# A change to a kernel

A Trainium2 kernel in raw Bass. Each change is traced through the code before it is run; then its result is given, and at the end why.

## The inputs

From the reference program:

~~~python
D_MODEL = 1024
BATCH = 1
SEQ = 1024
DEPTH = 2
DEC_BATCH = 1
DEC_SEQ = 32
PAST_LEN = 256
CHUNK = 64
Q_BLOCK = 128
N_A = (DEPTH + 1) // 2
N_B = DEPTH - N_A
PLE_DIM = 256
EPS = 1e-6
NEG = -1e30
H_A = 16
Q_RANK = 512
KV_RANK = 256
QK_NOPE = 64
QK_ROPE = 32
V_DIM = 64
ROPE_THETA = 10000.0
MLA_SCALE = (QK_NOPE + QK_ROPE) ** -0.5
H_B = 16
KV_H_B = 4
HD_B = 64
G_B = H_B // KV_H_B
FOX_SCALE = HD_B ** -0.5
FORGET_BIAS = 3.0
D_FF = ((8 * D_MODEL + 3 * 256 - 1) // (3 * 256)) * 256
kernel_name = "yoco_mla_fox_streaming_step"
_drawn_inputs = setup_inputs
def setup_inputs(seed: int = 0) -> dict:
    key = jax.random.key(seed)
    ks = iter(jax.random.split(key, 48))
    def nrm(shape, scale=1.0):
        return scale * jax.random.normal(next(ks), shape, jnp.float32)
    def gain(shape):
        return 1.0 + 0.05 * nrm(shape)
    d = D_MODEL
    return {
        "x_prompt": nrm((BATCH, SEQ, d)),
        "x_sample": nrm((DEC_BATCH, DEC_SEQ, d)),
        "p_prompt": nrm((DEPTH, BATCH, SEQ, PLE_DIM)),
        "p_sample": nrm((DEPTH, DEC_BATCH, DEC_SEQ, PLE_DIM)),
        "cache_ckv": nrm((N_A, DEC_BATCH, PAST_LEN, KV_RANK)),
        "cache_kr": nrm((N_A, DEC_BATCH, PAST_LEN, QK_ROPE)),
        "cache_k": nrm((DEC_BATCH, PAST_LEN, KV_H_B, HD_B)),
        "cache_v": nrm((DEC_BATCH, PAST_LEN, KV_H_B, HD_B)),
        "cache_logf": jax.nn.log_sigmoid(FORGET_BIAS + nrm((DEC_BATCH, PAST_LEN, H_B))),
        "w_dq": nrm((N_A, d, Q_RANK), d ** -0.5),
        "g_q": gain((N_A, Q_RANK)),
        "w_uq": nrm((N_A, Q_RANK, H_A * (QK_NOPE + QK_ROPE)), Q_RANK ** -0.5),
        "w_dkv": nrm((N_A, d, KV_RANK + QK_ROPE), d ** -0.5),
        "g_kv": gain((N_A, KV_RANK)),
        "w_uk": nrm((N_A, KV_RANK, H_A, QK_NOPE), KV_RANK ** -0.5),
        "w_uv": nrm((N_A, KV_RANK, H_A, V_DIM), KV_RANK ** -0.5),
        "w_oa": nrm((N_A, H_A * V_DIM, d), (H_A * V_DIM) ** -0.5),
        "g_shared": gain((d,)),
        "w_kb": nrm((d, KV_H_B * HD_B), d ** -0.5),
        "w_vb": nrm((d, KV_H_B * HD_B), d ** -0.5),
        "w_f": nrm((d, H_B), d ** -0.5),
        "b_f": FORGET_BIAS + 0.5 * nrm((H_B,)),
        "w_qb": nrm((N_B, d, H_B * HD_B), d ** -0.5),
        "w_ob": nrm((N_B, H_B * HD_B, d), (H_B * HD_B) ** -0.5),
        "g_mix_pre": gain((DEPTH, d)),
        "g_mix_post": gain((DEPTH, d)),
        "g_ffn_pre": gain((DEPTH, d)),
        "g_ffn_post": gain((DEPTH, d)),
        "w_gate": nrm((DEPTH, d, D_FF), d ** -0.5),
        "w_up": nrm((DEPTH, d, D_FF), d ** -0.5),
        "w_down": nrm((DEPTH, D_FF, d), D_FF ** -0.5),
        "w_ple": nrm((DEPTH, PLE_DIM, d), PLE_DIM ** -0.5),
        "g_ple_gate": gain((DEPTH, d)),
        "w_ple_gate": nrm((DEPTH, d, d), d ** -0.5),
        "g_ple_post": gain((DEPTH, d)),
    }
def setup_inputs(seed=0):
    import zlib
    import numpy as np
    out = dict(_drawn_inputs(seed))
    spreads = {}
    factors = {'g_ple_gate': 4.271}
    for name, (base, spread) in spreads.items():
        noise = np.random.default_rng([zlib.crc32(name.encode()), seed]).standard_normal(out[name].shape)
        drawn = base * np.exp(spread * noise) if base else spread * noise
        out[name] = __import__('jax').numpy.asarray(drawn.astype(out[name].dtype))
    for name, factor in factors.items():
        out[name] = (out[name] * factor).astype(out[name].dtype)
    return out
~~~

## The kernel

This version passes the check below. Parts that the changes do not touch are left out, as marked.

~~~python
from contextlib import ExitStack
import concourse.bass as bass
from concourse import mybir
F32 = mybir.dt.float32
F32R = mybir.dt.float32r
ACT = mybir.ActivationFunctionType
ALU = mybir.AluOpType
AX = mybir.AxisListType
P = 128
D = 1024
KD = D // P
SEQ, DEC, PAST = 1024, 32, 256
T = SEQ + DEC
TK = T + PAST
NB = 3
TB = T // NB
KB = 4
TKB = TK // KB
KT = (TK + P - 1) // P
H = 16
Q_RANK, KV_RANK, NOPE, ROPE, VD = 512, 256, 64, 32, 64
KVH, HD = 4, 64
PLE = 256
F = 2816
NF = F // P
EPS = 1e-6
NEG = -1e30
FOX_SCALE = HD ** -0.5
UW = 1024
LIN = [("dq", 4, "mix_pre0"), ("dkv", 2, "mix_pre0"), ("kr", 1, "mix_pre0"), ("uk", 2, None),
# ... lines 31 to 34 left out
GAINS = ["mix_pre0", "q", "mix_post0", "ffn_pre0", "ffn_post0", "ple_gate0", "ple_post0", "shared",
         "shared_v", "shared_v2", "mix_pre1", "mix_post1", "ffn_pre1", "ffn_post1", "ple_gate1",
         "ple_post1", "kv", "bf"]
GAIN_AT = {name: 8 * i for i, name in enumerate(GAINS)}
def unit_places():
    first, used, gained = {}, {}, {}
    at, use, gain = 0, [0, 0, 0], [0, 0, 0]
    for name, n, g in LIN:
        first[name], used[name], gained[name] = at, list(use), list(gain)
        at += n
        for u in range(n):
            s = u % 3 if name.startswith("ffn") else u % 2
            use[s] += 1
            if g is not None and s < 2:
                gain[s] += 1
    return first, used, gained, at
UNIT0, USED, GAINED, UNITS = unit_places()
GROUPS = [("dq", 12), ("dkv", 6), ("kr", 3), ("uk", 8 * KB), ("uv", 2 * KT), ("uq", 48), ("oa", 24),
          ("pe0", 24), ("pg0", 24), ("kb", 6), ("wf", 3), ("vb", 9), ("qb", 24), ("ob", 24),
          ("pe1", 24), ("pg1", 24)]
GROUP0 = {}
_at = 0
for _n, _c in GROUPS:
    GROUP0[_n] = _at
    _at += _c
LBANKS = 6
CHAIN = [("post", 0), ("post", 1), ("pre", 0), ("post", 2), ("pre", 1), ("pre", 2)]
NORMS = ([("s0", "pre", b) for b in range(NB)] + [("s1", "q", b) for b in range(NB)]
         + [("s1", "kv", b) for b in range(NB)]
         + [(s, k, b) for s in ("s2", "s3", "s4", "s5", "s6") for k, b in CHAIN]
         + [("s7", "post", b) for b in range(NB)])
NORM_AT = {n: i for i, n in enumerate(NORMS)}
POST_GAIN = {"s2": "mix_post0", "s3": "ffn_post0", "s4": "ple_post0", "s5": "mix_post1",
             "s6": "ffn_post1", "s7": "ple_post1"}
ORDER = [7, 0, 6, 1, 5, 4, 2, 8, 3]
STEPS = len(ORDER)
PAIR = 2 * STEPS
T_LAG = 3
PV_LAG, OUT_LAG = 2, 3
CHUNKS = []
for _s in range(PAIR):
    _i = ORDER[_s % STEPS]
    _n = 3 if _i == 8 else _i + 1
    CHUNKS += [(_s, _i, _k, min(4, _n - _k)) for _k in range(0, _n, 4)]
HC = len(CHUNKS) // 2
OUT_AFTER = {4: 0, 8: 1, 3: 2}
def chunk(c):
    s, i, k0, n = CHUNKS[c % (2 * HC)]
    last = k0 + n == (3 if i == 8 else i + 1)
    return s + c // (2 * HC) * PAIR, i, k0, n, last
def chunks_of(s):
    at = s // PAIR * 2 * HC
    return [at + c for c, x in enumerate(CHUNKS) if x[0] == s % PAIR]
D_AT = [16 + (9 * d) // 2 for d in range(24)]
PER_UNIT = {"dq": 3, "dkv": 3, "kr": 3, "uk": 4 * KB, "uv": KT, "uq": 6, "oa": 3, "pe0": 12, "pg0": 3,
            "kb": 3, "wf": 3, "vb": 9, "qb": 3, "ob": 3, "pe1": 12, "pg1": 3}
def group_after(name, slot, j):
    if name == "vb":
        return GROUP0[name] + 9
    return j * (2 * PER_UNIT[name]) + (GROUP0[name] + PER_UNIT[name] * (slot + 1))
HI_COUNT = [sum(n[1] != "post" for n in NORMS[:k + 1]) for k in range(len(NORMS))]
def build_program(nc, io):
    with ExitStack() as ctx:
        base = (nc.sbuf_base + 31) // 32 * 32
        end = nc.sbuf_usable_end
        def at(name, shape, dt, offset):
            n = 4
            for x in shape[1:]:
                n *= x
            n = (n + 31) // 32 * 32
            assert base + offset + n <= end, (name, base + offset + n - end)
            return nc.alloc_sbuf_tensor_at(name, shape, dt, offset=base + offset), offset + n
        res, o = at("residual", [P, KD, T], F32, 0)
        n_off = o
# ... lines 109 to 118 left out
        NGC = 8 * len(GAINS)
# ... lines 120 to 124 left out
        ident, o = at("ident", [P, P], F32, o)
# ... lines 126 to 133 left out
        assert o <= top
        cc, o = at("cached_latent", [P, 2, PAST], F32, scr + 4 * (2 * KD * TB + 4 * TB))
        krf, o = at("rope_key", [ROPE, T], F32, o)
        assert o <= top
# ... lines 138 to 141 left out
        praw, o = at("ple_raw", [P, 2, T], F32, scr)
        ph, o = at("ple_hi", [P, 2, T], F32R, o)
        pl, o = at("ple_lo", [P, 2, T], F32R, o)
        gt, o = at("gate", [P, 2, TB], F32, o)
        assert o <= top
        yo = scr - 4 * KD * T
        fz, o = at("forget_z", [H, T], F32, yo)
        fe, o = at("forget_e", [H, T], F32, o)
        fu, o = at("forget_u", [H, T], F32, o)
        fl, o = at("forget_l", [H, T], F32, o)
        flog, o = at("forget_log", [H, TK], F32, o)
        fcum, o = at("forget_cum", [H, TK], F32, o)
        qh, o = at("q_hi", [P, 2, T], F32R, attn_off)
        ql, o = at("q_lo", [P, 2, T], F32R, o)
        kh, o = at("k_hi", [P, 2, TK], F32R, o)
        kl, o = at("k_lo", [P, 2, TK], F32R, o)
        vh, o = at("v_hi", [P, 2, KT, VD], F32R, o)
        vl, o = at("v_lo", [P, 2, KT, VD], F32R, o)
        pr, o = at("probs", [P, 3, SEQ], F32, o)
        pth, o = at("probs_t_hi", [P, 2, 4, P], F32R, o)
        ptl, o = at("probs_t_lo", [P, 2, 4, P], F32R, o)
        nmx, o = at("neg_max", [P, 2], F32, o)
        rsum, o = at("row_sum", [P, 2], F32, o)
        rinv, o = at("row_inv", [P, 2], F32, o)
        assert o <= top
        rawoff = attn_off - 3 * UW * 4
        qraw, o = at("q_raw", [P, T], F32, rawoff)
        kraw, o = at("k_raw", [P, TK], F32, o)
        vraw, o = at("v_raw", [P, KT, VD], F32, o)
        assert o == attn_off
        ps = ctx.enter_context(nc.psum_tensor("ps", [P, 8, 512], F32))
        def sem(name):
            return ctx.enter_context(nc.semaphore(name))
        const_in = sem("const_in")
        ones_set = sem("ones_set")
        const_r = sem("const_r")
        x_in = [sem(f"x_in{b}") for b in range(NB)]
        w_raw = [sem(f"w_raw{s}") for s in range(3)]
        w_gain = [sem(f"w_gain{s}") for s in range(2)]
        w_hi = [sem(f"w_hi{s}") for s in range(3)]
        w_rdy = [sem(f"w_rdy{s}") for s in range(3)]
        lin_rd = sem("lin_rd")
# ... lines 184 to 201 left out
        at_kr, at_fix = sem("at_kr"), sem("at_fixed_rows")
        at_s, at_t, at_pv = sem("at_scores"), sem("at_turned"), sem("at_pv")
        at_nm, at_r, at_p, at_lo, at_olo = (sem("at_negmax"), sem("at_rinv"), sem("at_probs"),
                                            sem("at_pt_lo"), sem("at_o_lo"))
        at_e, at_hi, at_ohi = sem("at_exp"), sem("at_pt_hi"), sem("at_o_hi")
        fences = {e: sem(f"fence_{e}") for e in ("pe", "act", "dve", "pool", "sp")}
        def fence(eng, me, n):
            eng.drain().then_inc(fences[me], 1)
            for e, s in fences.items():
                if e != me:
                    eng.wait_ge(s, n)
        def bank(g):
            return g % LBANKS
        kA, vA, qA, qB, nck = io["kA"], io["vA"], io["qA"], io["qB"], io["nck"]
        def turned(c, buf):
            _, i, _, n, _ = chunk(c)
            v = ps[:, 4 + c % 2, :].rearrange("p (t q) -> p t q", q=P)
            if i < 8:
                return [(buf[:, c % 2, 0:n, :], v[:, 0:n, :])]
            return [(buf[:, c % 2, 0:2, 0:DEC], v[:, 0:2, 0:DEC]), (buf[0:DEC, c % 2, 2, 0:DEC], v[0:DEC, 2, 0:DEC])]
        def out_part(c, i, buf):
            _, tile, _, _, last = chunk(c)
            hp = c // HC
            rows = slice(64 * (hp % 2), 64 * (hp % 2) + 64)
            pair = i + (-1 if c < 0 else 0)
            part = OUT_AFTER[tile]
            cols, src = ((slice(512, SEQ), ps[0:VD, 7, :]), (slice(SEQ, T), ps[0:VD, 7, 0:DEC]),
                         (slice(0, 512), ps[0:VD, 6, :]))[part]
            return buf[rows, pair, cols], src, 3 * hp + part + 1
        def is_out(c):
            return chunk(c)[4] and chunk(c)[1] in OUT_AFTER
        block = ctx.enter_context(nc.Block())
        @block.sync
        def _(sp):
            def load_unit(name, slot, use, unit):
                if not (isinstance(use, int) and use == 0):
                    sp.wait_ge(w_rdy[slot], use)
                sp.dma_start(wraw[:, slot, :], io["units"][unit]).then_inc(w_raw[slot], 16)
            def lin_load(name, j):
                load_unit(name, j % 2, USED[name][j % 2] + j // 2, UNIT0[name] + j)
            def lin_load_pair(name, i):
                for s in range(2):
                    load_unit(name, s, i + USED[name][s], i * 2 + (UNIT0[name] + s))
            sp.dma_start(gains[:], io["gains"]).then_inc(const_in, 16)
            sp.dma_start(ident[:], io["ident"]).then_inc(const_in, 16)
            for b in range(NB):
                sp.dma_start(res[:, :, b * TB:(b + 1) * TB], io["xT"][:, :, b * TB:(b + 1) * TB]).then_inc(x_in[b], 16)
                if b == 0:
# ... lines 250 to 255 left out
            lin_load("dq", 3)
            for name in ("dkv", "kr"):
                for j in range(dict((n, c) for n, c, _ in LIN)[name]):
                    lin_load(name, j)
# ... lines 260 to 266 left out
            sp.dma_start(cs[:], io["cs"]).then_inc(tab_in, 16)
            def store(slot, dst, src, waits, count=1):
                for s, v in waits:
                    sp.wait_ge(s, v)
                sp.dma_start(dst, src).then_inc(st_out[slot], 16)
            for m in range(8):
                if m < 2:
# ... lines 274 to 296 left out
            def attn_loads(layer, h, first):
                if not first:
                    sp.wait_ge(at_split, h + layer * H)
                n = 0
                if layer == 0:
                    sp.dma_start(qraw[:], qA[h]).then_inc(at_raw, 16)
                    sp.dma_start(kraw[0:NOPE, :], io["kA_h"][h]).then_inc(at_raw, 16)
                    sp.dma_start(vraw[:, 0:KT - 1, :], io["vA_full"][h]).then_inc(at_raw, 16)
                    sp.dma_start(vraw[0:TK % P, KT - 1, :], io["vA_last"][h]).then_inc(at_raw, 16)
                else:
                    sp.dma_start(qraw[0:HD, :], qB[h]).then_inc(at_raw, 16)
                    sp.dma_start(kraw[HD:HD + 1, :], nck[h]).then_inc(at_raw, 16)
            def attn_loads_kv(kv):
                sp.dma_start(kraw[0:HD, 0:T], io["kT_h"][kv]).then_inc(at_raw, 16)
                sp.dma_start(kraw[0:HD, T:TK], io["ckT"][kv]).then_inc(at_raw, 16)
                sp.dma_start(vraw[:, 0:8, :], io["v_full"][kv]).then_inc(at_raw, 16)
                sp.dma_start(vraw[0:DEC, 8, :], io["v_new"][kv]).then_inc(at_raw, 16)
                sp.dma_start(vraw[DEC:P, 8, :], io["cv0"][kv]).then_inc(at_raw, 16)
                sp.dma_start(vraw[:, 9, :], io["cv1"][kv]).then_inc(at_raw, 16)
                sp.dma_start(vraw[0:DEC, 10, :], io["cv2"][kv]).then_inc(at_raw, 16)
            for r in range(2):
                rows = slice(NOPE + r * ROPE, NOPE + (r + 1) * ROPE)
# ... lines 319 to 386 left out
        def _(pool):
            LAST = {}
            def split(slot, use, gain, gained=None, free=None):
                raw = wraw[:, slot, :]
                pool.wait_ge(w_raw[slot], use * 16 + 16)
                if gain is not None:
                    g = gains[:, GAIN_AT[gain]:GAIN_AT[gain] + 8].unsqueeze(2).to_broadcast((P, 8, P))
                    raw8 = raw.rearrange("p (k m) -> p k m", k=8)
                    pool.tensor_tensor(raw8, raw8, g, ALU.mult).then_inc(w_gain[slot], 1)
                    pool.wait_ge(w_gain[slot], gained + 1)
                if free is not None:
                    pool.wait_ge(*free)
                pool.tensor_tensor(wh[:, slot, :], raw, ones[:, 0:1].to_broadcast((P, UW)), ALU.mult).then_inc(w_hi[slot], 1)
                pool.wait_ge(w_hi[slot], use + 1)
                pool.tensor_tensor(wl[:, slot, :], raw, wh[:, slot, :].bitcast(F32), ALU.subtract).then_inc(w_rdy[slot], 1)
            def lin_split(name, j, gain):
                s = j % 2
                split(s, USED[name][s] + j // 2, gain, GAINED[name][s] + j // 2, LAST.get(s))
                LAST[s] = (lin_rd, group_after(name, s, j // 2))
            def lin_split_loop(name, gain, n=4):
                for s in range(2):
                    split(s, USED[name][s], gain, GAINED[name][s], LAST.get(s))
                with pool.Fori(1, n) as i:
                    for s in range(2):
                        split(s, i + USED[name][s], gain, i + GAINED[name][s],
                              (lin_rd, (i - 1) * (2 * PER_UNIT[name]) + group_after(name, s, 0)))
                for s in range(2):
                    LAST[s] = (lin_rd, group_after(name, s, n - 1))
            def attn_split(layer, parity, h, first):
                pool.wait_ge(at_raw, h * 64 + 64 if layer == 0 else h * 144 + (16 * 4 * H - 144 * H + 144))
                if not first:
                    pool.wait_ge(at_pv, h * HC - HC)
                krows = NOPE if layer == 0 else HD + 1
                qrows = P if layer == 0 else HD
# ... lines 421 to 473 left out
                def tile(f, down_free):
                    split(0, f + (u[0] + 1), gain, f + (g[0] + 1), (fg_rd, f * 3 + (3 * f0 + 3)))
                    split(2, f + u[2], None, None, down_free)
                    split(1, f + (u[1] + 1), gain, f + (g[1] + 1), (fu_rd, f * 3 + (3 * f0 + 3)))
# ... lines 478 to 508 left out
        def _(pe):
            def three(out, ah, al, bh, bl, first, last):
                nc.tensor.matmul(out, ah, bh, start=first, stop=False)
                nc.tensor.matmul(out, ah, bl, start=False, stop=False)
                return nc.tensor.matmul(out, al, bh, start=False, stop=last)
            def wcols(slot, c0, n):
                return wh[:, slot, c0:c0 + n], wl[:, slot, c0:c0 + n]
            def bank_free(g):
                if not isinstance(g, int) or g >= LBANKS:
                    pe.wait_ge(lin_ev, g - (LBANKS - 1))
            def lin_unit(g0, b0, slot, use, xh, xl, K, heads, M, blocks, first_waits=()):
                pe.wait_ge(w_rdy[slot], use + 1)
                n = 0
                for m in range(heads):
                    for b, (c, w) in enumerate(blocks):
                        if m == 0 and first_waits:
                            for s, v in first_waits[b]:
                                pe.wait_ge(s, v)
# ... lines 527 to 533 left out
            TBL = [(b * TB, TB) for b in range(NB)]
            def lin_static(name, xh, xl, K=8, heads=1, M=P, blocks=TBL, waits=()):
                n = {nm: c for nm, c, _ in LIN}[name]
                per = heads * len(blocks)
                for j in range(n):
                    g = GROUP0[name] + j * per
                    lin_unit(g, g, j % 2, USED[name][j % 2] + j // 2, xh, xl, K, heads, M, blocks,
                             waits if j == 0 else ())
            def lin_loop(name, xh, xl, K=8, heads=1, waits=()):
                per = heads * NB
                for b in waits:
                    for s, v in b:
                        pe.wait_ge(s, v)
                with pe.Fori(0, 4) as i:
                    for s in range(2):
                        g = GROUP0[name] + s * per
                        lin_unit(i * (2 * per) + g, g, s, i + USED[name][s], xh, xl, K, heads, P, TBL)
            def norm(key, K):
                k = NORM_AT[key]
                pe.wait_ge(n_sq, k + 1)
                if k:
                    pe.wait_ge(n_rt, k)
                for j in range(K):
                    mm = nc.tensor.matmul(ps[:, 7, 0:TB], ones[:], sq[:, k % 2, j, :], start=(j == 0), stop=(j == K - 1))
                mm.then_inc(n_mm, 1)
            def norm_chain(s):
                for kind, b in CHAIN:
                    norm((s, kind, b), KD)
            def n_ready(s, kind="pre"):
                return [[(n_done, NORM_AT[s, kind, b] + 1)] for b in range(NB)]
# ... lines 564 to 567 left out
            lin_static("dkv", nh, nl)
            lin_static("kr", nh, nl, M=2 * ROPE)
            for kind, K in (("q", 4), ("kv", 2)):
                for b in range(NB):
                    norm(("s1", kind, b), K)
            fence(pe, "pe", 1)
            KBL = [(b * TKB, TKB) for b in range(KB)]
            lin_static("uk", cvh, cvl, K=2, heads=4, blocks=KBL)
            for half in range(2):
                pe.wait_ge(w_rdy[half], USED["uv"][half] + 1)
                for kt in range(KT):
                    g = GROUP0["uv"] + half * KT + kt
                    rows = min(P, TK - kt * P)
                    bank_free(g)
                    for k in range(2):
                        c = slice(kt * P, kt * P + rows)
                        bh, bl = wcols(half, k * 512, 512)
                        mm = three(ps[0:rows, bank(g), :], cvh[:, k, c], cvl[:, k, c], bh, bl, k == 0, k == 1)
                    mm.then_inc(lin_rd, 1)
            lin_loop("uq", nh, nl, K=4, heads=2)
            fence(pe, "pe", 2)
            def attn_pe(layer):
                rows = P if layer == 0 else HD + 1
                base_n = layer * H * STEPS
                def scores(pair_no, s, first):
                    hp, i = s // STEPS, ORDER[s % STEPS]
                    if s % STEPS == 0:
                        pe.wait_ge(at_split, pair_no * 2 + (layer * H + hp + 1))
                    if not (first and s < 2):
                        pe.wait_ge(at_e, pair_no * PAIR + (base_n + s - 1))
                    qc = slice(i * P, i * P + (P if i < 8 else DEC))
                    M = P if i < 8 else DEC
                    k0, k1 = (0, (i + 1) * P) if i < 8 else (SEQ, TK)
                    buf = 2 * (s % 2)
                    masked = i < 8 or layer == 1
                    nb = 0
                    c = k0
                    while c < k1:
                        w = min(512, k1 - c)
                        out = ps[0:M, buf + nb, 0:w]
                        dg = masked and (c + w == k1 if i < 8 else c == k0)
                        mm = three(out, qh[0:rows, hp, qc], ql[0:rows, hp, qc], kh[0:rows, hp, c:c + w],
                                   kl[0:rows, hp, c:c + w], True, not dg)
                        if dg:
                            dc = w - P if i < 8 else 0
                            mm = nc.tensor.matmul(ps[0:M, buf + nb, dc:dc + M], ident_r[0:M, 0:M],
                                                  mask_r[0:M, layer, 0:M], start=False, stop=True)
                        c += w
                        nb += 1
                    mm.then_inc(at_s, 1)
                base_c = layer * H * HC
                def turn_waits(i, c, first):
                    s, _, k0, _, _ = chunk(c)
                    if k0 == 0:
                        pe.wait_ge(at_p, i * PAIR + (base_n + s + 1))
                    if not (first and c < 2):
                        pe.wait_ge(at_lo, i * (2 * HC) + (base_c + c - 1))
                def turn(i, c, first):
                    s, tile, k0, n, _ = chunk(c)
                    M = P if tile < 8 else DEC
                    if tile < 8:
                        turn_waits(i, c, first)
                    for j in range(n):
                        kt = k0 + j
                        kr = P if (tile < 8 or kt < 2) else DEC
                        mm = nc.tensor.transpose(ps[0:kr, 4 + c % 2, j * P:j * P + M],
                                                 pr[0:M, s % 3, kt * P:kt * P + kr], ident[0:M, 0:M])
                    mm.then_inc(at_t, 1)
                def pv(i, c, first):
                    _, tile, k0, n, last = chunk(c)
                    hp = c // HC
                    if k0 == 0:
                        need = {7: 3 * hp - 1, 0: 3 * hp, 8: 3 * hp + 1}.get(tile)
                        if need is not None and not (first and need <= 0):
                            pe.wait_ge(at_olo, i * 6 + (3 * layer * H + need))
                    pe.wait_ge(at_lo, i * (2 * HC) + (base_c + c + 1))
                    M = P if tile < 8 else DEC
                    if tile < 8:
                        out = ps[0:VD, 6 + tile // 4, (tile % 4) * P:(tile % 4 + 1) * P]
                    else:
                        out = ps[0:VD, 7, 0:DEC]
                    for j in range(n):
                        kt = k0 + j
                        kr = P if (tile < 8 or kt < 2) else DEC
                        vt = kt if tile < 8 else 8 + kt
                        mm = three(out, vh[0:kr, hp % 2, vt, :], vl[0:kr, hp % 2, vt, :], pth[0:kr, c % 2, j, 0:M],
                                   ptl[0:kr, c % 2, j, 0:M], kt == 0, last and j == n - 1)
                    mm.then_inc(at_pv, 1)
                def pair(i, first, drain=False):
                    for s in range(T_LAG if drain else PAIR):
                        if not drain:
                            scores(i, s, first)
                        for c in chunks_of(s - T_LAG):
                            if c < 0 and first:
                                continue
                            sample = chunk(c)[1] == 8
# ... lines 664 to 666 left out
                            turn(i, c, first)
                            if (c >= PV_LAG or not first) and not sample:
                                pv(i, c - PV_LAG, first)
                    if drain:
                        for c in range(-PV_LAG, 0):
                            pv(i, c, False)
                pair(0, True)
                with pe.Fori(1, H // 2) as i:
                    pair(i, False)
# ... lines 676 to 682 left out
                def down(f, par, d):
                    m, b = d // NB, d % NB
                    if d == 0:
                        pe.wait_ge(w_rdy[2], f + (u[2] + 1))
                        pe.wait_ge(f_lo, f * 3 + (3 * f0 + 3))
                    if not (isinstance(f, int) and f == 0 and layer == 0 and d < 2):
                        pe.wait_ge(f_acc, f * 24 + (24 * f0 + d - 1))
                    mm = three(ps[:, 6 + d % 2, 0:TB], wh[:, 2, m * P:(m + 1) * P], wl[:, 2, m * P:(m + 1) * P],
                               hh[:, par, b * TB:(b + 1) * TB], hl[:, par, b * TB:(b + 1) * TB], True, True)
                    mm.then_inc(fd_rd, 1)
# ... lines 693 to 720 left out
            def tail_pe(layer):
                s0 = 2 + 3 * layer
                lin_loop(("oa", "ob")[layer], nh, nl)
                norm_chain(f"s{s0}")
                ffn_pe(layer)
                norm_chain(f"s{s0 + 1}")
                pe.wait_ge(p_lo, layer + 1)
                lin_static(f"pe{layer}", ph, pl, K=2, heads=4)
                lin_loop(f"pg{layer}", nh, nl, waits=n_ready(f"s{s0 + 1}"))
# ... lines 730 to 753 left out
        def _(act):
            def take(g, b, out, rows, w, func=ACT.Copy, **kw):
                act.wait_ge(lin_rd, g + 1)
                nc.scalar.activation(out, ps[0:rows, b, 0:w], func, **kw).then_inc(lin_ev, 1)
            SRC = {"q": (0, 4), "kv": (4, 2)}
            def squares(key, waits):
                k = NORM_AT[key]
                s, kind, b = key
# ... lines 762 to 770 left out
                else:
                    k0, K = SRC[kind]
                    src = y[:, k0:k0 + K, c]
                nc.scalar.activation(sq[:, k % 2, 0:K, :], src, ACT.Square).then_inc(n_sq, 1)
            def rest(key, hi_waits=()):
                k = NORM_AT[key]
                s, kind, b = key
# ... lines 778 to 783 left out
                if kind != "post":
# ... lines 785 to 794 left out
                    src = y[:, 6:8, c] if kind == "kv" else sq[:, k % 2, 0:K, :]
                    nc.scalar.activation(out, src, ACT.Copy).then_inc(n_hi, 1)
            def norms(keys, waits, hi_waits=()):
                last = None
                for key in keys:
                    squares(key, waits(key))
                    if last:
                        rest(last, hi_waits)
                    last = key
                rest(last, hi_waits)
            def chain_waits(ready):
                def waits(key):
                    s, kind, b = key
                    if kind == "post":
                        return ready[b]
                    return [(n_done, NORM_AT[s, "post", b] + 1)]
                return waits
# ... lines 812 to 818 left out
            for b in range(NB):
                g = GROUP0["kr"] + b
                take(g, bank(g), y[0:2 * ROPE, 6, b * TB:(b + 1) * TB], 2 * ROPE, TB)
            norms([("s1", "q", b) for b in range(NB)] + [("s1", "kv", b) for b in range(NB)],
                  lambda key: [(lin_ev, GROUP0["kr"] + 3)])
            act.wait_ge(cache_in, 16)
            nc.scalar.activation(cvh[:, :, T:TK], cc[:], ACT.Copy).then_inc(cc_hi, 1)
# ... lines 826 to 830 left out
                    g = GROUP0["uk"] + m * KB + b
                    take(g, bank(g), stg[:, m % 2, b * TKB:(b + 1) * TKB], P, TKB)
            for g in range(2 * KT):
                rows = min(P, TK - (g % KT) * P)
                act.wait_ge(st_out[g % 2], 16 * (4 + g // 2))
                take(GROUP0["uv"] + g, bank(GROUP0["uv"] + g), stg[0:rows, g % 2, 0:512], rows, 512)
            with act.Fori(0, 4) as i:
                for h in range(4):
                    act.wait_ge(st_out[h % 2], i * 32 + 16 * (4 + KT + h // 2))
                    for b in range(NB):
                        g = GROUP0["uq"] + h * NB + b
                        take(i * 12 + g, bank(g), stg[:, h % 2, b * TB:(b + 1) * TB], P, TB)
            fence(act, "act", 2)
            def attn_act(layer):
                base_n, base_c = layer * H * STEPS, layer * H * HC
                def exps(i, s, first):
                    tile = ORDER[s % STEPS]
                    M = P if tile < 8 else DEC
                    n = (tile + 1) * P if tile < 8 else TK - SEQ
                    act.wait_ge(at_nm, i * PAIR + (base_n + s + 1))
                    if not (first and s < 3):
                        act.wait_ge(at_t, i * (2 * HC) + (base_c + chunks_of(s - 3)[-1] + 1))
                    src = ps[0:M, 2 * (s % 2):2 * (s % 2) + 2, :].rearrange("p a b -> p (a b)")[:, 0:n]
                    nc.scalar.activation(pr[0:M, s % 3, 0:n], src, ACT.Exp, bias=nmx[0:M, s % 2:s % 2 + 1],
                                         accum_out=rsum[0:M, s % 2:s % 2 + 1]).then_inc(at_e, 1)
                def hi(i, c, first):
                    act.wait_ge(at_t, i * (2 * HC) + (base_c + c + 1))
                    if not (first and c < 2):
                        act.wait_ge(at_pv, i * (2 * HC) + (base_c + c - 1))
                    for dst, src in turned(c, pth):
                        last = nc.scalar.activation(dst, src, ACT.Copy)
                    last.then_inc(at_hi, 1)
                def outs(i, c):
                    if is_out(c):
                        dst, src, _ = out_part(c, i, nh)
                        act.wait_ge(at_pv, i * (2 * HC) + (base_c + c + 1))
                        nc.scalar.activation(dst, src, ACT.Copy).then_inc(at_ohi, 1)
                def pair(i, first, drain=False):
                    for s in range(T_LAG if drain else PAIR):
                        todo = [] if drain else [s]
                        for c in chunks_of(s - T_LAG):
                            if c >= 0 or not first:
                                hi(i, c, first)
                            if c >= OUT_LAG or not first:
                                outs(i, c - OUT_LAG)
                            while todo:
                                exps(i, todo.pop(), first)
                    if drain:
                        for c in range(-OUT_LAG, 0):
                            outs(i, c)
                pair(0, True)
                with act.Fori(1, H // 2) as i:
                    pair(i, False)
                pair(H // 2, False, True)
            attn_act(0)
            fence(act, "act", 3)
            def ffn_act(layer):
                f0 = layer * NF
                def tile(f, par, first):
                    for b in range(NB):
                        act.wait_ge(fg_rd, f * 3 + (3 * f0 + b + 1))
                        if not (first and layer == 0):
                            act.wait_ge(f_lo, f * 3 + (3 * f0 + b - 2))
                        nc.scalar.activation(sg[:, b, :], ps[:, b, 0:TB], ACT.Silu).then_inc(f_sg, 1)
                    for b in range(NB):
                        act.wait_ge(f_u, f * 3 + (3 * f0 + b + 1))
                        if not first:
                            if not (isinstance(f, int) and f + f0 < 2):
                                act.wait_ge(fd_rd, f * 24 + (24 * f0 - 24))
                        nc.scalar.activation(hh[:, par, b * TB:(b + 1) * TB], sg[:, b, :], ACT.Copy).then_inc(f_hi, 1)
# ... lines 901 to 925 left out
                def gates(i, first):
                    for n in range(2 * NB):
                        g = GROUP0[f"pg{layer}"] + n
                        if not (first and n < 2):
                            act.wait_ge(g_mul, i * 6 + (24 * layer + n - 1))
                        take(i * 6 + g, bank(g), gt[:, n % 2, :], P, TB, ACT.Sigmoid)
# ... lines 932 to 952 left out
            act.wait_ge(fx_a, 1)
            nc.scalar.activation(fe[:], fe[:], ACT.Exp, scale=-1.0).then_inc(fx_a, 1)
            act.wait_ge(fx_v, 1)
            nc.scalar.activation(fl[:], fu[:], ACT.Ln).then_inc(fx_a, 1)
# ... lines 957 to 972 left out
        def _(dve):
            V = nc.vector
            def norm(key):
# ... lines 976 to 979 left out
                K = {"q": 4, "kv": 2}.get(kind, KD)
                raw = sq[:, k % 2, 0:K, :]
                dve.wait_ge(n_rt, k + 1)
                V.reciprocal(rs[:, k % 2, :], rt[:, k % 2, :]).then_inc(n_rs, 1)
                dve.wait_ge(n_rs, k + 1)
                by = rs[:, k % 2, :].unsqueeze(1).to_broadcast((P, K, TB))
                if kind == "kv":
                    V.tensor_tensor(raw, src, by, ALU.mult).then_inc(kv_raw, 1)
                    dve.wait_ge(kv_raw, b + 1)
                    for j in range(K):
# ... lines 990 to 993 left out
                else:
                    V.tensor_tensor(raw, src, by, ALU.mult).then_inc(n_ap, 1)
                if kind == "post":
                    dve.wait_ge(n_ap, k + 1)
# ... lines 998 to 1011 left out
            dve.wait_ge(const_in, 48)
            V.tensor_copy(ident_r[:], ident[:])
            V.tensor_copy(mask_r[:], y[:, 0, 0:2 * P].rearrange("p (a q) -> p a q", a=2)).then_inc(const_r, 1)
            dve.wait_ge(tab_in, 16)
            for b in range(NB):
                c = slice(b * TB, (b + 1) * TB)
                dve.wait_ge(lin_ev, GROUP0["kr"] + b + 1)
                V.tensor_tensor(y[0:ROPE, 6, c], y[0:ROPE, 6, c], krt[0:ROPE, c], ALU.mult)
                V.tensor_tensor(krf[:, c], y[ROPE:2 * ROPE, 6, c], krt[ROPE:2 * ROPE, c], ALU.mult).then_inc(kr_a, 1)
                dve.wait_ge(kr_a, b + 1)
                V.tensor_tensor(krf[:, c], krf[:, c], y[0:ROPE, 6, c], ALU.add).then_inc(kr_done, 1)
            dve.wait_ge(kr_done, NB)
            for kind in ("q", "kv"):
                for b in range(NB):
                    norm(("s1", kind, b))
            dve.wait_ge(cc_hi, 1)
            V.tensor_tensor(cvl[:, :, T:TK], cc[:], cvh[:, :, T:TK].bitcast(F32), ALU.subtract).then_inc(cc_lo, 1)
            fence(dve, "dve", 1)
            dve.wait_ge(tab_in, 32)
            with dve.Fori(0, 4) as i:
                for h in range(4):
                    for b in range(NB):
                        c = slice(b * TB, (b + 1) * TB)
                        dve.wait_ge(lin_ev, i * 12 + (GROUP0["uq"] + h * NB + b + 1))
                        V.tensor_tensor(stg[:, h % 2, c], stg[:, h % 2, c], cs[:, c], ALU.mult).then_inc(q_done, 1)
            fence(dve, "dve", 2)
            def attention(layer):
                base_n, base_c = layer * H * STEPS, layer * H * HC
                def shape(s):
                    tile = ORDER[s % STEPS]
                    return (P, (tile + 1) * P) if tile < 8 else (DEC, TK - SEQ)
                def neg_max(i, s):
                    M, n = shape(s)
                    dve.wait_ge(at_s, i * PAIR + (base_n + s + 1))
                    src = ps[0:M, 2 * (s % 2):2 * (s % 2) + 2, :].rearrange("p a b -> p (a b)")[:, 0:n]
                    V.tensor_reduce(nmx[0:M, s % 2:s % 2 + 1], src, AX.X, ALU.max, negate=True).then_inc(at_nm, 1)
                def normalise(i, s):
                    M, n = shape(s)
                    dve.wait_ge(at_e, i * PAIR + (base_n + s + 1))
                    V.reciprocal(rinv[0:M, s % 2:s % 2 + 1], rsum[0:M, s % 2:s % 2 + 1]).then_inc(at_r, 1)
                    dve.wait_ge(at_r, i * PAIR + (base_n + s + 1))
                    V.tensor_scalar(pr[0:M, s % 3, 0:n], pr[0:M, s % 3, 0:n], rinv[0:M, s % 2:s % 2 + 1],
                                    None, ALU.mult).then_inc(at_p, 1)
                def lo(i, c):
                    dve.wait_ge(at_hi, i * (2 * HC) + (base_c + c + 1))
                    for (dst, src), (hi, _) in zip(turned(c, ptl), turned(c, pth)):
                        last = V.tensor_tensor(dst, src, hi.bitcast(F32), ALU.subtract)
                    last.then_inc(at_lo, 1)
                def outs(i, c):
                    if is_out(c):
                        dst, src, n = out_part(c, i, nl)
                        dve.wait_ge(at_ohi, i * 6 + (3 * layer * H + n))
                        V.tensor_tensor(dst, src, out_part(c, i, nh)[0].bitcast(F32), ALU.subtract).then_inc(at_olo, 1)
                def pair(i, first, drain=False):
                    for s in range(T_LAG if drain else PAIR):
                        if not drain:
                            neg_max(i, s)
                        todo = [s - 1] if (s >= 1 or not first) and not (drain and s > 0) else []
                        while todo:
                            normalise(i, todo.pop())
                        for c in chunks_of(s - T_LAG):
                            if c >= 0 or not first:
                                lo(i, c)
                            if c >= OUT_LAG or not first:
                                outs(i, c - OUT_LAG)
                    if drain:
                        for c in range(-OUT_LAG, 0):
                            outs(i, c)
                pair(0, True)
                with dve.Fori(1, H // 2) as i:
                    pair(i, False)
                pair(H // 2, False, True)
            def ffn(layer):
                f0 = layer * NF
                events = sorted([(p, "down", d) for d, p in enumerate(D_AT)]
                                + [(72 + 24 * (b + 1), "mul", b) for b in range(NB)]
                                + [(108 + 21 * b, "lo", b) for b in range(NB)])
                def down(f, d, first):
                    m, b = d // NB, d % NB
                    c = slice(b * TB, (b + 1) * TB)
                    dve.wait_ge(fd_rd, f * 24 + (24 * f0 + d + 1))
                    if first:
                        V.tensor_copy(y[:, m, c], ps[:, 6 + d % 2, 0:TB]).then_inc(f_acc, 1)
                    else:
                        V.tensor_tensor(y[:, m, c], ps[:, 6 + d % 2, 0:TB], y[:, m, c], ALU.add).then_inc(f_acc, 1)
                def tile(f, par, first, second=False):
                    for _, what, x in events:
# ... lines 1099 to 1102 left out
                        elif what == "mul":
                            dve.wait_ge(f_sg, f * 3 + (3 * f0 + x + 1))
                            dve.wait_ge(fu_rd, f * 3 + (3 * f0 + x + 1))
                            V.tensor_tensor(sg[:, x, :], ps[:, 3 + x, 0:TB], sg[:, x, :], ALU.mult).then_inc(f_u, 1)
                        else:
                            dve.wait_ge(f_hi, f * 3 + (3 * f0 + x + 1))
# ... lines 1109 to 1117 left out
            def tail(layer):
# ... lines 1119 to 1126 left out
                with dve.Fori(0, 4) as i:
                    for n in range(2 * NB):
                        c = slice((n % NB) * TB, (n % NB + 1) * TB)
                        dve.wait_ge(lin_ev, i * 6 + (GROUP0[f"pg{layer}"] + n + 1))
                        V.tensor_tensor(y[:, i * 2 + n // NB, c], gt[:, n % 2, :], y[:, i * 2 + n // NB, c],
                                        ALU.mult).then_inc(g_mul, 1)
            attention(0)
            fence(dve, "dve", 3)
# ... lines 1135 to 1139 left out
            def chained(ins):
                link[0] += 1
                ins.then_inc(fx_v, 1)
                dve.wait_ge(fx_v, link[0])
# ... lines 1144 to 1151 left out
            dve.wait_ge(cache_in, 32)
            def scan(cols, initial):
                n = cols.stop - cols.start
                chained(V.tensor_tensor_scan(fcum[:, cols], ones[0:H, 0:1].to_broadcast((H, n)), flog[:, cols],
                                             initial, ALU.mult, ALU.add))
# ... lines 1157 to 1166 left out
def _weight_units(np, w):
    def cols(m, width=P):
        r, c = m.shape
        return m.reshape(r // P, P, c // width, width).transpose(2, 1, 0, 3).reshape(c // width, P, -1)
    def packed(tiles, n):
        t, p, c = tiles.shape
        return tiles.reshape(t // n, n, p, c).transpose(0, 2, 1, 3).reshape(t // n, p, n * c)
    def padded(m):
        out = np.zeros((m.shape[0], P), m.dtype)
        out[:, :m.shape[1]] = m
        return cols(out)
    def swapped(m):
        return np.concatenate([m[..., ROPE // 2:], m[..., :ROPE // 2]], -1)
    uq = w["w_uq"][0].reshape(Q_RANK, H, NOPE + ROPE)
    uq = np.concatenate([uq, swapped(uq[..., NOPE:])], -1).reshape(Q_RANK, H * P)
    kr = w["w_dkv"][0][:, KV_RANK:]
    def ffn(i):
        g, u = cols(w["w_gate"][i]), cols(w["w_up"][i])
        d = w["w_down"][i].reshape(NF, P, D)
        order = [g[0], u[0]]
        for f in range(NF - 1):
            order += [g[f + 1], d[f], u[f + 1]]
        return np.stack(order + [d[NF - 1]])
    def moving(m, per):
        r, c = m.shape
        return m.reshape(r // P // per, per, P, c).transpose(0, 2, 1, 3).reshape(-1, P, per * c)
# ... lines 1193 to 1208 left out
    def tiles(v):
        return v.reshape(-1, P).T
    def eight(v, places):
        out = np.zeros((P, 8), v.dtype)
        t = tiles(v)
        for j, k in enumerate(places):
            out[:, j] = t[:, k]
        return out
# ... lines 1217 to 1219 left out
    cols = {"mix_pre0": eight(w["g_mix_pre"][0], every), "q": eight(w["g_q"][0], [0, 1, 2, 3] * 2),
            "mix_post0": eight(w["g_mix_post"][0], every), "ffn_pre0": eight(w["g_ffn_pre"][0], every),
            "ffn_post0": eight(w["g_ffn_post"][0], every), "ple_gate0": eight(w["g_ple_gate"][0], every),
            "ple_post0": eight(w["g_ple_post"][0], every), "shared": eight(w["g_shared"], every),
            "shared_v": eight(w["g_shared"], [0, 0, 1, 1, 2, 2, 3, 3]),
            "shared_v2": eight(w["g_shared"], [4, 4, 5, 5, 6, 6, 7, 7]),
# ... lines 1226 to 1244 left out
def kernel(**w):
# ... lines 1246 to 1249 left out
    krt, cs, masks, ident = _position_tables(np)
# ... lines 1251 to 1265 left out
    io = {n: nc.dram_tensor(n, a.shape, F32, kind="ExternalInput").ap() for n, a in arrays.items()}
    def dram(name, shape, kind="Internal"):
        io[name] = nc.dram_tensor(name, shape, F32, kind=kind).ap()
# ... lines 1269 to 1294 left out
    def rows(a):
        a = c(a.T)
        return a[None, :SEQ], a[None, SEQ:]
# ... lines 1298 to 1306 left out
~~~

## The check

Each version is built for the chip and then run in the instruction-level simulator with its race detector on. The run must end, and the outputs must be finite and agree with the reference within bounds. A version can fail by a data race, a semaphore race, a deadlock, NaN or inf, wrong values, a read of memory that it has not written, or a refusal by the build. The simulator fills memory that was never written with NaN and refuses most reads of bytes that still belong to an earlier tile. The race detector takes semaphore waits and drains, with what follows from them, as order. Queue order serves between TensorE's matmuls and transposes, except in the row-tile case below; on another engine it does not order a compute instruction's write after an earlier compute instruction's read, whatever the distance. It also counts as data races, when nothing orders them, two engines on one PSUM bank and 32-partition quadrant, reads included; two matmuls from different row tiles of one tiling mode into one bank and quadrant; and two Pool instructions in which different Q7 cores both read or both write the same 16 partitions, the cores being counted from each operand's start partition. A wait on an engine's compute instruction covers its earlier compute instructions. Most reads of SBUF or PSUM bytes last written under another tensor's name are refused, padding included.

## Change 1, to the kernel above

~~~diff
--- before.py
+++ after.py
@@ -66,7 +66,7 @@
 NORM_AT = {n: i for i, n in enumerate(NORMS)}
 POST_GAIN = {"s2": "mix_post0", "s3": "ffn_post0", "s4": "ple_post0", "s5": "mix_post1",
              "s6": "ffn_post1", "s7": "ple_post1"}
-ORDER = [7, 0, 6, 1, 5, 4, 2, 8, 3]
+ORDER = [7, 6, 0, 1, 5, 4, 2, 8, 3]
 STEPS = len(ORDER)
 PAIR = 2 * STEPS
 T_LAG = 3
@@ -77,7 +77,22 @@
     _n = 3 if _i == 8 else _i + 1
     CHUNKS += [(_s, _i, _k, min(4, _n - _k)) for _k in range(0, _n, 4)]
 HC = len(CHUNKS) // 2
-OUT_AFTER = {4: 0, 8: 1, 3: 2}
+KEYS = [(_i + 1) * P for _i in range(8)] + [DEC + PAST]
+S_BANK = {7: 0, 6: 2, 0: 0, 1: 1, 5: 2, 4: 0, 2: 2, 8: 3, 3: 2}
+PROB_AT = {_i: sum(KEYS[:_i]) for _i in range(9)}
+OUT_PARTS = sorted([(4, 5, 6, 7), (8,), (0, 1, 2, 3)], key=lambda _t: max(ORDER.index(_i) for _i in _t))
+OUT_AFTER = {max(_t, key=ORDER.index): _p for _p, _t in enumerate(OUT_PARTS)}
+PART_OF = {_i: _p for _p, _t in enumerate(OUT_PARTS) for _i in _t}
+def score_banks(s):
+    i = ORDER[s % STEPS]
+    return range(S_BANK[i], S_BANK[i] + (KEYS[i] + 511) // 512)
+def banks_before(s):
+    return next(t for t in range(s - 1, s - STEPS - 1, -1) if set(score_banks(t)) & set(score_banks(s)))
+def part_needed(tile, hp):
+    if tile != min(OUT_PARTS[PART_OF[tile]], key=ORDER.index):
+        return None
+    return (3 * hp + PART_OF[4] + 1 if tile == 8
+            else 3 * (hp - 1) + (PART_OF[8] if tile > 3 else PART_OF[0]) + 1)
 def chunk(c):
     s, i, k0, n = CHUNKS[c % (2 * HC)]
     last = k0 + n == (3 if i == 8 else i + 1)
@@ -157,12 +172,12 @@
         kl, o = at("k_lo", [P, 2, TK], F32R, o)
         vh, o = at("v_hi", [P, 2, KT, VD], F32R, o)
         vl, o = at("v_lo", [P, 2, KT, VD], F32R, o)
-        pr, o = at("probs", [P, 3, SEQ], F32, o)
+        pr, o = at("probs", [P, sum(KEYS)], F32, o)
         pth, o = at("probs_t_hi", [P, 2, 4, P], F32R, o)
         ptl, o = at("probs_t_lo", [P, 2, 4, P], F32R, o)
-        nmx, o = at("neg_max", [P, 2], F32, o)
-        rsum, o = at("row_sum", [P, 2], F32, o)
-        rinv, o = at("row_inv", [P, 2], F32, o)
+        nmx, o = at("neg_max", [P, STEPS], F32, o)
+        rsum, o = at("row_sum", [P, STEPS], F32, o)
+        rinv, o = at("row_inv", [P, STEPS], F32, o)
         assert o <= top
         rawoff = attn_off - 3 * UW * 4
         qraw, o = at("q_raw", [P, T], F32, rawoff)
@@ -225,9 +240,12 @@
             rows = slice(64 * (hp % 2), 64 * (hp % 2) + 64)
             pair = i + (-1 if c < 0 else 0)
             part = OUT_AFTER[tile]
-            cols, src = ((slice(512, SEQ), ps[0:VD, 7, :]), (slice(SEQ, T), ps[0:VD, 7, 0:DEC]),
-                         (slice(0, 512), ps[0:VD, 6, :]))[part]
+            cols, src = ((slice(SEQ, T), ps[0:VD, 7, 0:DEC]) if tile == 8 else
+                         (slice(512, SEQ), ps[0:VD, 7, :]) if tile > 3 else (slice(0, 512), ps[0:VD, 6, :]))
             return buf[rows, pair, cols], src, 3 * hp + part + 1
+        def score_tile(tile):
+            M = P if tile < 8 else DEC
+            return ps[0:M, 0:4, :].rearrange("p a b -> p (a b)")[:, 512 * S_BANK[tile]:512 * S_BANK[tile] + KEYS[tile]]
         def is_out(c):
             return chunk(c)[4] and chunk(c)[1] in OUT_AFTER
         block = ctx.enter_context(nc.Block())
@@ -593,12 +611,12 @@
                     hp, i = s // STEPS, ORDER[s % STEPS]
                     if s % STEPS == 0:
                         pe.wait_ge(at_split, pair_no * 2 + (layer * H + hp + 1))
-                    if not (first and s < 2):
-                        pe.wait_ge(at_e, pair_no * PAIR + (base_n + s - 1))
+                    if not (first and banks_before(s) < 0):
+                        pe.wait_ge(at_e, pair_no * PAIR + (base_n + banks_before(s) + 1))
                     qc = slice(i * P, i * P + (P if i < 8 else DEC))
                     M = P if i < 8 else DEC
                     k0, k1 = (0, (i + 1) * P) if i < 8 else (SEQ, TK)
-                    buf = 2 * (s % 2)
+                    buf = S_BANK[i]
                     masked = i < 8 or layer == 1
                     nb = 0
                     c = k0
@@ -631,13 +649,14 @@
                         kt = k0 + j
                         kr = P if (tile < 8 or kt < 2) else DEC
                         mm = nc.tensor.transpose(ps[0:kr, 4 + c % 2, j * P:j * P + M],
-                                                 pr[0:M, s % 3, kt * P:kt * P + kr], ident[0:M, 0:M])
+                                                 pr[0:M, PROB_AT[tile] + kt * P:PROB_AT[tile] + kt * P + kr],
+                                                 ident[0:M, 0:M])
                     mm.then_inc(at_t, 1)
                 def pv(i, c, first):
                     _, tile, k0, n, last = chunk(c)
                     hp = c // HC
                     if k0 == 0:
-                        need = {7: 3 * hp - 1, 0: 3 * hp, 8: 3 * hp + 1}.get(tile)
+                        need = part_needed(tile, hp)
                         if need is not None and not (first and need <= 0):
                             pe.wait_ge(at_olo, i * 6 + (3 * layer * H + need))
                     pe.wait_ge(at_lo, i * (2 * HC) + (base_c + c + 1))
@@ -846,13 +865,12 @@
                 def exps(i, s, first):
                     tile = ORDER[s % STEPS]
                     M = P if tile < 8 else DEC
-                    n = (tile + 1) * P if tile < 8 else TK - SEQ
+                    k = s % STEPS
                     act.wait_ge(at_nm, i * PAIR + (base_n + s + 1))
-                    if not (first and s < 3):
-                        act.wait_ge(at_t, i * (2 * HC) + (base_c + chunks_of(s - 3)[-1] + 1))
-                    src = ps[0:M, 2 * (s % 2):2 * (s % 2) + 2, :].rearrange("p a b -> p (a b)")[:, 0:n]
-                    nc.scalar.activation(pr[0:M, s % 3, 0:n], src, ACT.Exp, bias=nmx[0:M, s % 2:s % 2 + 1],
-                                         accum_out=rsum[0:M, s % 2:s % 2 + 1]).then_inc(at_e, 1)
+                    if not (first and s < STEPS):
+                        act.wait_ge(at_t, i * (2 * HC) + (base_c + chunks_of(s - STEPS)[-1] + 1))
+                    nc.scalar.activation(pr[0:M, PROB_AT[tile]:PROB_AT[tile] + KEYS[tile]], score_tile(tile), ACT.Exp,
+                                         bias=nmx[0:M, k:k + 1], accum_out=rsum[0:M, k:k + 1]).then_inc(at_e, 1)
                 def hi(i, c, first):
                     act.wait_ge(at_t, i * (2 * HC) + (base_c + c + 1))
                     if not (first and c < 2):
@@ -1037,21 +1055,19 @@
             fence(dve, "dve", 2)
             def attention(layer):
                 base_n, base_c = layer * H * STEPS, layer * H * HC
-                def shape(s):
-                    tile = ORDER[s % STEPS]
-                    return (P, (tile + 1) * P) if tile < 8 else (DEC, TK - SEQ)
                 def neg_max(i, s):
-                    M, n = shape(s)
+                    k, tile = s % STEPS, ORDER[s % STEPS]
+                    M = P if tile < 8 else DEC
                     dve.wait_ge(at_s, i * PAIR + (base_n + s + 1))
-                    src = ps[0:M, 2 * (s % 2):2 * (s % 2) + 2, :].rearrange("p a b -> p (a b)")[:, 0:n]
-                    V.tensor_reduce(nmx[0:M, s % 2:s % 2 + 1], src, AX.X, ALU.max, negate=True).then_inc(at_nm, 1)
+                    V.tensor_reduce(nmx[0:M, k:k + 1], score_tile(tile), AX.X, ALU.max, negate=True).then_inc(at_nm, 1)
                 def normalise(i, s):
-                    M, n = shape(s)
+                    k, tile = s % STEPS, ORDER[s % STEPS]
+                    M = P if tile < 8 else DEC
+                    p = pr[0:M, PROB_AT[tile]:PROB_AT[tile] + KEYS[tile]]
                     dve.wait_ge(at_e, i * PAIR + (base_n + s + 1))
-                    V.reciprocal(rinv[0:M, s % 2:s % 2 + 1], rsum[0:M, s % 2:s % 2 + 1]).then_inc(at_r, 1)
+                    V.reciprocal(rinv[0:M, k:k + 1], rsum[0:M, k:k + 1]).then_inc(at_r, 1)
                     dve.wait_ge(at_r, i * PAIR + (base_n + s + 1))
-                    V.tensor_scalar(pr[0:M, s % 3, 0:n], pr[0:M, s % 3, 0:n], rinv[0:M, s % 2:s % 2 + 1],
-                                    None, ALU.mult).then_inc(at_p, 1)
+                    V.tensor_scalar(p, p, rinv[0:M, k:k + 1], None, ALU.mult).then_inc(at_p, 1)
                 def lo(i, c):
                     dve.wait_ge(at_hi, i * (2 * HC) + (base_c + c + 1))
                     for (dst, src), (hi, _) in zip(turned(c, ptl), turned(c, pth)):
~~~

### Trace

1. Hunks, in diff order:
   - ORDER swaps tiles 0 and 6.
   - New tables: KEYS, S_BANK, PROB_AT, OUT_PARTS, OUT_AFTER, PART_OF, score_banks, banks_before, part_needed.
   - `probs` becomes [P, sum(KEYS)], and neg_max, row_sum and row_inv get STEPS columns.
   - out_part picks its columns by tile. score_tile is new (PSUM banks 0-3).
   - scores: at_e wait value and starting bank.
   - turn: the pr index. pv: its at_olo threshold.
   - exps: the at_t wait goes from s-3 to s-9; pr, nmx and rsum indices change.
   - neg_max and normalise: the same new indices.

2. Tables.
   - KEYS = 128, 256, ..., 1024, 288, and its sum is 4608 + 288 = 4896.
   - PROB_AT = 0, 128, 384, 768, 1280, 1920, 2688, 3584, 4608, so the regions are disjoint. Tile 8 ends at 4896, the tensor's end.
   - turn reads tile 8, kt 2, at 4608+256 to 4608+288, exactly what exps wrote. Tile 7, kt 7, ends at 4608. All reads lie inside written columns.

3. Space.
   - pr grows from 12288 to 19584 bytes, 7296 more. The three small vectors go from 32 to 64 bytes each, 96 more, so growth is 7392 bytes.
   - `top` and `attn_off` are set in left-out lines, so the total cannot be formed.
   - y and the scratch overlays sit in the same upper area: y is 33792 bytes, and cc starts 28160 bytes past scr. The sum from attn_off is 16896 + 20992 + 11264 + 19584 + 8192 + 192 = 77120 bytes. Nothing printed shows this overrunning, but the size remains a residual risk.

4. Do any two live score tiles share a bank? Steps 0-8 hold tiles 7,6,0,1,5,4,2,8,3 in banks {0,1},{2,3},{0},{1},{2,3},{0,1},{2},{3},{2}. By hand, banks_before is:
   - s=0: -4 (tile 4)
   - s=1: -1
   - s=2: 0
   - s=3: 0
   - s=4: 1
   - s=5: 3
   - s=6: 4
   - s=7: 4
   - s=8: 6
   - s=9: 5
   - s=10: 8

   It returns only the latest sharer. For s=10, bank 3 was last used by s=7, but at_e is counted in ACT order, so reaching step 8 covers step 7. For s=5, step 3 covers step 2.

5. The wait `pair_no * PAIR + (base_n + banks_before(s) + 1)` gives these values in layer 0:
   - i=0, s=2: 1, exp of step 0 done.
   - i=1, s=0: 15, step 14 (tile 4) done.
   - i=7, s=1: 126, step -1 of that pair done.

   exps itself waits for at_nm of its step, so at_e also covers the DVE read of that bank. The Trainium skill's PSUM page makes any two engines in one bank and quadrant a collision. PE, DVE and ACT are here kept apart per bank, since each reused bank waits for its last reader. On the first pair only s=0 and s=1 skip the wait; they cover banks 0-3, the set the old `s < 2` covered, and in layer 0 `fence(pe, "pe", 2)` stands in front.

6. Accumulation flags. Each score piece starts with start=True in its own bank, and the mask matmul adds into columns of that piece. Tile 0 in bank 0 and tile 1 in bank 1 are complete groups one after another. Tile 5 (768 keys) splits 512+256 over banks 2 and 3, and its mask goes at dc = 128 in bank 3, keys 640-767. Tile 4 (640 keys) has its last piece 128 wide, dc = 0 in bank 1. score_tile starts at 512*S_BANK, which matches `buf + nb`.

7. pr reuse. exps(s) overwrites the region of step s-9 and waits for at_t of `chunks_of(s - STEPS)[-1]`.
   - For i=1, s=0: chunks_of(-9) starts from -26. The step-9 chunks are 13 and 14, giving -13 and -12, so the wait value is 26-12+1 = 15, both turns of tile 7 in the second head.
   - For s=17 the step is 8, chunk 12, value 13 on the first pair, tile 3 of head 0.

   The turn had waited for at_p of its step, so the DVE scaling is covered as well. For the sample tile, turn_waits is called in the left-out lines of PE's pair, which the change leaves alone.

8. Could the small columns race, now reused after nine steps?
   - nmx[k] is rewritten by neg_max(s) after at_s(s). PE issued scores(s) after at_e of at least step s-4, later than s-9, so ACT's read is over.
   - rsum[k] is rewritten by exps(s) after at_nm(s), which follows the reciprocal of step s-9 on DVE.
   - rinv[k] is the same-engine case: reciprocal(s) writes after tensor_scalar(s-9) read. Its wait at_e(s) rests on ACT's at_t wait for s-9, which rests on at_p(s-9). The order is carried by semaphores, so the write is safe. The read of rinv after its write keeps the at_r wait.

9. Drain and negative steps. normalise(8, -1) uses k = 8 and tile 3, and at_e value 144. That is the last step of head 15 and is reachable. Nine columns per head and PAIR = 18 keep k the same across loop trips.

10. Chunks. The new sequence is tile 7: 0,1; 6: 2,3; 0: 4; 1: 5; 5: 6,7; 4: 8,9; 2: 10; 8: 11; 3: 12, with HC still 13. Closing chunks are 9, 11 and 12 as before. OUT_PARTS sorts by last index 5, 7, 8, giving (4..7), (8,), (0..3), so OUT_AFTER is {4:0, 8:1, 3:2}. out_part returns columns 512:1024 from bank 7, 1024:1056 from bank 7 and 0:512 from bank 6, with counts 3*hp+1, +2, +3, unchanged.

11. part_needed. Group openers are 7, 8 and 0.
   - Tile 7: 3(hp-1)+1+1 = 3hp-1.
   - Tile 0: 3(hp-1)+2+1 = 3hp.
   - Tile 8: 3hp+0+1.

   Tile 6 follows 7 in bank 7 and tile 1 follows 0 in bank 6, so neither needs a wait. Each tile's pv chunks stay consecutive, so no start flag falls inside another open group.

12. Deadlock?
   - scores(s) waits for an exp at least two steps back, never closer than before.
   - ACT runs exps(s) after hi of the first chunk of s-3, whose turn PE issues after scores(s). Its new at_t wait is for s-9, turned six steps earlier.
   - pv(4) of tile 0 needs outs(-1), issued at chunk 2 on ACT and DVE; PE asks for it only after turn(6). pv(0) asks for outs(-2), issued at chunk 1, and PE issues pv(-1) after turn(1) before it.
   - DVE at step s waits for at_s(s), then at_e(s-1), then hi of the chunk. No edge leads back.

13. Operands. score_tile is a contiguous view of up to two banks read by ACT or DVE, with one PSUM input each. Accumulator and bias are [M,1] fp32 columns in SBUF. Nothing is new in kind.

14. Weighing. The riskiest new access is PE's write of reused score banks. It is closed by `pe.wait_ge(at_e, pair_no * PAIR + (base_n + banks_before(s) + 1))`. The pr overwrite is closed by the at_t wait for `chunks_of(s - STEPS)[-1]`. The sum against the unseen `top` stays the only open point. The forecast is a pass.

Verdict before the run: it passes the check (chance of passing: 89 in 100).

### Result

The version passed the check.

## Why change 1 passed

A near version deadlocked:

~~~text
DeadlockException: Deadlock detected!
simulate(): machine quiescent with 23 timeline(s) still parked — deadlock:
  core 0 I-1008: parked on SemWait { wait: SyncWait { sync_type: semaphore, id: 163, ant_name: Some("at_pv"), wait_mode: sem_ge_reg, wait_value: None, wait_reg: Some("Pool_tmp_1005") }, receive_overhead_ns: 35 }
  core 0 I-11799: parked on SemWait { wait: SyncWait { sync_type: semaphore, id: 170, ant_name: Some("at_pt_hi"), wait_mode: sem_ge_imm, wait_value: Some(13), wait_reg: None }, receive_overhead_ns: 7 }
[cut]
~~~

From that version to this one:

~~~diff
--- before.py
+++ after.py
@@ -67,5 +67,5 @@
 POST_GAIN = {"s2": "mix_post0", "s3": "ffn_post0", "s4": "ple_post0", "s5": "mix_post1",
              "s6": "ffn_post1", "s7": "ple_post1"}
-ORDER = [7, 6, 0, 5, 1, 4, 8, 2, 3]
+ORDER = [7, 6, 0, 1, 5, 4, 2, 8, 3]
 STEPS = len(ORDER)
 PAIR = 2 * STEPS
@@ -79,5 +79,5 @@
 HC = len(CHUNKS) // 2
 KEYS = [(_i + 1) * P for _i in range(8)] + [DEC + PAST]
-S_BANK = {7: 0, 6: 2, 0: 0, 5: 2, 1: 0, 4: 0, 8: 2, 2: 3, 3: 2}
+S_BANK = {7: 0, 6: 2, 0: 0, 1: 1, 5: 2, 4: 0, 2: 2, 8: 3, 3: 2}
 PROB_AT = {_i: sum(KEYS[:_i]) for _i in range(9)}
 OUT_PARTS = sorted([(4, 5, 6, 7), (8,), (0, 1, 2, 3)], key=lambda _t: max(ORDER.index(_i) for _i in _t))
~~~

Sample tile 8 opens its output group with a wait for `at_olo`, since its PV writes the first 32 columns of bank 7, over part of tile 4's output, and tiles 4 to 7 are read out of that bank together. With hp = 0, `part_needed` gives 1, so PV needs DVE's `outs(9)`, where chunk 9 ends tile 4.

With `OUT_LAG` 3, DVE issues `outs(9)` behind `lo(12)`. `lo(12)` waits for `at_hi` 13, and ACT's `hi(12)` waits for `at_pv` 11, meaning PV through chunk 10. By the code, a PV that needs `outs(x)` must therefore be chunk x+2 or later.

`ORDER = [7, 6, 0, 1, 5, 4, 2, 8, 3]` puts tile 2 at chunk 10 and tile 8 at chunk 11. `pv(10)` needs no `at_olo`, so `hi(12)`, `lo(12)` and `outs(9)` finish, and `pv(11)` follows.

The near order runs 4, 8, 2, which makes tile 8 chunk 10. `pv(10)` then waits for `outs(9)`, which sits behind `lo(12)`, behind `hi(12)`, behind `pv(10)`: a cycle. The message shows a wait on `at_pt_hi` for 13, exactly the wait of `lo(12)` in the first pair. Pool's `at_pv` wait is likely downstream, in `attn_split`. The PE and ACT waits are cut from the message. The near `S_BANK` is not needed for this cycle.

On a chip. No chip run of this version is shown, and a pass in the simulator leaves that open.

The trace in hindsight. The forecast was right. One side remark in step 5 is false: the old `s < 2` steps wrote banks 0 to 2 only, since tile 0 there took one bank from `buf` 2, so bank 3 is newly written without an `at_e` wait at `s` = 1. In layer 0 the fence that step 5 names stands in front of it, so the verdict does not change. Step 12 carries the deadlock verdict but is incomplete: it tests `pv(0)` against `outs(-2)` and `pv(4)` against `outs(-1)`, and omits the opener `pv(11)` against `outs(9)`, whose margin of two chunks is as tight as that of `pv(0)`. Step 11 had the formula "Tile 8: 3hp+0+1" and step 10 had closing chunk 9, so the margin could have been counted. The bank tables and wait values of steps 4 and 5 recount correctly and close the reused score banks. Step 3 left the space sum open against an unseen `top`; the accepted build settles it. Step 7 rested on left-out lines for the sample tile's turn waits; the pass shows no fault there.

To carry over. When a software-pipelined tile order changes, take each wait for a lagged output and count, in chunks, whether the instruction it needs is queued behind work that itself needs the waiting one. Here tile 8 must open at least two chunks after the chunk that closes tiles 4 to 7.
